# A change to a kernel

A Trainium2 kernel in raw Bass. Each change is traced through the code before it is run; then its result is given, and at the end why.

## The inputs

From the reference program:

~~~python
D_MODEL = 2048
BATCH = 1
SEQ = 256
DEPTH = 1
CHUNK = 64
N_MIXERS = 2
EPS = 1e-6
GLA_HEADS = 4
GLA_KEY_WIDTH = D_MODEL // 2
GLA_VAL_WIDTH = D_MODEL
GLA_DK = GLA_KEY_WIDTH // GLA_HEADS
GLA_DV = GLA_VAL_WIDTH // GLA_HEADS
GLA_GATE_RANK = 16
GLA_GATE_TEMP = 16.0
GLA_IN_WIDTH = 2 * GLA_KEY_WIDTH + 2 * GLA_VAL_WIDTH + GLA_GATE_RANK
S5_WIDTH = D_MODEL // 2
S5_GROUP = 16
S5_GROUPS = S5_WIDTH // S5_GROUP
S5_STATE = 64
S5_DT_MIN = 1e-3
S5_DT_MAX = 1e-1
S5_EIG_CLIP = -1e-4
MLP_HIDDEN = 4 * D_MODEL
N_HEADS = 8
HEAD_DIM = 128
ATTN_W = N_HEADS * HEAD_DIM
MOBA_BLOCK = 256
MOBA_TOPK = 3
MOBA_QCHUNK = 64
N_BUCKETS = 32
MAX_DISTANCE = 128
LRU_W = D_MODEL // 2
LRU_BLOCKS = 8
LRU_BW = LRU_W // LRU_BLOCKS
LRU_CONV = 4
LRU_C = 8.0
SC_W = D_MODEL // 2
SC_CONV = 3
D_FF = 4 * D_MODEL
N_BRANCH = 3
IN_SPLITS = (ATTN_W, ATTN_W, ATTN_W, LRU_W, LRU_W, SC_W, SC_W, SC_W, N_BRANCH * D_MODEL)
N_IN = sum(IN_SPLITS)
_drawn_inputs = setup_inputs
def setup_inputs(seed=0):
    out = dict(first_inputs(seed))
    for name, value in second_inputs(seed + 1).items():
        if name != "x":
            out[name + "_2"] = value
    return out
def setup_inputs(seed=0):
    import zlib
    import numpy as np
    out = dict(_drawn_inputs(seed))
    spreads = {}
    factors = {'gla_o_norm': 5.062,
     'mlp_norm': 2.989,
     'norm_mix_g_2': 2.793,
     'gate_b_2': 8.0,
     'rel_table_2': 6.578,
     'lru_ba_2': 64.0,
     'lru_bx_2': 28.693,
     'norm_mlp_g_2': 11.793,
     'final_g_2': 7.798,
     'lru_conv_b_2': 7.747}
    for name, (base, spread) in spreads.items():
        noise = np.random.default_rng([zlib.crc32(name.encode()), seed]).standard_normal(out[name].shape)
        drawn = base * np.exp(spread * noise) if base else spread * noise
        out[name] = __import__('jax').numpy.asarray(drawn.astype(out[name].dtype))
    for name, factor in factors.items():
        out[name] = (out[name] * factor).astype(out[name].dtype)
    return out
~~~

## The kernel

This version passes the check below. Parts that the changes do not touch are left out, as marked.

~~~python
from contextlib import ExitStack, contextmanager
import numpy as np
import concourse.bass as bass
from concourse import mybir
F32 = mybir.dt.float32
F32R = mybir.dt.float32r
ALU = mybir.AluOpType
ACT = mybir.ActivationFunctionType
AX_X = mybir.AxisListType.X
P = 128
T = 256
TT = T // P
D = 2048
KT = D // P
NB = 256
UK = 4
SLOTS = 4
PAIRS = KT // 2
EPS = 1e-6
HEADS, DK, DV, CHUNK = 4, 256, 512, 64
NCH = T // CHUNK
KEYW, VALW, RANK, TEMP = 1024, 2048, 16, 16.0
HID = 4 * D
NCK = HID // D
AH, AD = 8, 128
NBUCKET, MAXDIST = 32, 128
LW, CONV, SCONV = 1024, 4, 3
LKT = LW // P
NEG = -1e30
BW = 3 * P
STREAM = [("gk", 4, 4), ("gv", 8, 4), ("gq", 4, 4), ("gr", 8, 4), ("go", 8, 4), ("m1", 64, 4),
# ... lines 32 to 39 left out
ROUNDS = _u // SLOTS
MIX_UNITS = (4, 2, 4, 2, 4, 2)
# ... lines 42 to 45 left out
ROWS = {}
# ... lines 47 to 52 left out
ROWS_A = _r
# ... lines 54 to 58 left out
ROWS_B = _r - P
CHUNK_PAIRS = [(0, 1), (0, 2), (0, 3), (1, 2), (1, 3), (2, 3)]
class Steps:
    def __init__(self, eng, sem):
        self.eng, self.sem, self.n, self.count = eng, sem, 0, 0
    def done(self, ins):
        ins.then_inc(self.sem, 1)
        self.n, self.count = self.n + 1, self.count + 1
        self.eng.wait_ge(self.sem, self.n)
    @contextmanager
    def loop(self, lo, hi, per):
        start, count = self.n, self.count
        with self.eng.Fori(lo, hi) as i:
            self.n = start + (i - lo) * per
            yield i
            assert self.count - count == per, (self.count - count, per)
        self.n, self.count = start + (hi - lo) * per, count + (hi - lo) * per
def bucket_rows():
    dist = (T - 1) - np.arange(BW)
    n = np.maximum(dist, 0)
    exact = NBUCKET // 2
    nf = np.maximum(n, 1).astype(np.float32)
    large = exact + (np.log(nf / np.float32(exact)) / np.float32(np.log(MAXDIST / exact))
                     * np.float32(NBUCKET - exact)).astype(np.int32)
    b = np.where(n < exact, n, np.minimum(large, NBUCKET - 1))
    b = np.where(dist < 0, NBUCKET, b)
    return (np.arange(NBUCKET + 1)[:, None] == b[None, :]).astype(np.float32)
def build(nc, a, out, scratch):
    ctx = ExitStack()
    top = [4352]
    def at(name, shape, dt=F32, offset=None):
        size = -(-int(np.prod(shape[1:])) * 4 // 32) * 32
        if offset is None:
            offset = top[0]
            top[0] += size
        return nc.alloc_sbuf_tensor_at(name, shape, dt, offset=offset)
    KB = 1024
# ... lines 96 to 108 left out
    xtok = at("xtok", [P, TT, D], offset=arena_z)
    vtok = at("vtok", [P, TT, VALW], offset=arena_z)
    kT = at("kT", [P, 8, T], offset=arena_z + 16 * KB)
    qT = at("qT", [P, 8, T], offset=arena_z + 24 * KB)
    osb = at("osb", [P, KT, T], offset=arena_g)
    bias_rows = at("bias_rows", [P, AH, BW], offset=arena_h)
    wgs = at("wgs", [P, KT, 2, P], F32R, offset=arena_h + 12 * KB)
    keys_dec = at("keys_dec", [P, 2, 2, 6, CHUNK], offset=arena_h + 12 * KB)
    scores_sb = at("scores_sb", [P, 2, 2, T], offset=arena_h + 18 * KB)
    osq = at("osq", [P, 4, T], offset=arena_h + 22 * KB)
    wg_raw = at("wg_raw", [P, KT, RANK], offset=arena_h + 28 * KB)
# ... lines 120 to 153 left out
    dec = at("dec", [P, 6, LKT])
    btot = at("btot", [P, NCH, LKT])
    glow = at("glow", [RANK, T], offset=arena_g + 12 * KB)
    wgu = at("wgu", [RANK, KEYW], offset=arena_g + 8 * KB)
# ... lines 158 to 164 left out
    def psum(name, shape):
        return ctx.enter_context(nc.psum_tensor(name, shape, F32))
    acc = psum("acc", [P, 2, 2, 2, T])
    flat = [psum(f"misc{i}", [P, 2 * T]) for i in range(4)]
    M = [m[:].rearrange("p (a b) -> p a b", a=2) for m in flat]
    def sem(name):
        return ctx.enter_context(nc.semaphore(name))
# ... lines 172 to 179 left out
    par_landed, wg_landed, tab_landed = sem("par_landed"), sem("wg_landed"), sem("tab_landed")
    const_done, zero_done, table_ready = sem("const_done"), sem("zero_done"), sem("table_ready")
    gain_landed, par_mm, par_done, x_mm = sem("gain_landed"), sem("par_mm"), sem("par_done"), sem("x_mm")
    bias_mm, bias_copied, bias_out, skew_landed = (sem("bias_mm"), sem("bias_copied"),
                                                   sem("bias_out"), sem("skew_landed"))
    bias_free = sem("bias_free")
    wg_hi, wg_ready, glow_mm, glow_corr, glow_done = (sem("wg_hi"), sem("wg_ready"), sem("glow_mm"),
                                                      sem("glow_corr"), sem("glow_done"))
    gate_mm, gate_abs, gate_min, gate_ln = (sem("gate_mm"), sem("gate_abs"), sem("gate_min"),
                                            sem("gate_ln"))
    rcol_mm, rcol_done = sem("rcol_mm"), sem("rcol_done")
    suffix_done, suffix_exp, dec_diff, dec_done = (sem("suffix_done"), sem("suffix_exp"),
                                                   sem("dec_diff"), sem("dec_done"))
    kd_ready, sc_mm, sc_copied, o_mm, o_copied = (sem("kd_ready"), sem("sc_mm"), sem("sc_copied"),
                                                  sem("o_mm"), sem("o_copied"))
    osum_done, onorm_mm, ostd_done = sem("osum_done"), sem("onorm_mm"), sem("ostd_done")
    qk_mm, attn_max, attn_exp, attn_ready = (sem("qk_mm"), sem("attn_max"), sem("attn_exp"),
                                             sem("attn_ready"))
    at_mm, at_copied, pv_mm, ya_hi, ya_done = (sem("at_mm"), sem("at_copied"), sem("pv_mm"),
                                               sem("ya_hi"), sem("ya_done"))
    qkv_ready, xc_ready, wax_landed = sem("qkv_ready"), sem("xc_ready"), sem("wax_landed")
    ga_mm, gx_mm, ga_act, gx_act = sem("ga_mm"), sem("gx_mm"), sem("ga_act"), sem("gx_act")
    lru_v, lru_s, lru_done, lam_in, lam_out = (sem("lru_v"), sem("lru_s"), sem("lru_done"),
                                               sem("lam_in"), sem("lam_out"))
    y_mm, y_copied, y_scaled, out_done = sem("y_mm"), sem("y_copied"), sem("y_scaled"), sem("out_done")
    act_steps, dve_steps, pool_steps = sem("act_steps"), sem("dve_steps"), sem("pool_steps")
    def prm(name, j=0, n=1):
        r = ROWS[name][0] + j
        return par[:, bass.ds(r, n)] if not isinstance(r, int) else par[:, r:r + n]
    def bc(ap, n=2):
        return ap[:].unsqueeze(1).to_broadcast([P, n, T])
    def kt_of(t, k):
        return t[:, k] if isinstance(k, int) else t[:, bass.ds(k, 1)].squeeze(1)
    def pair(t, i):
        return t[:, bass.ds(2 * i, 2)] if not isinstance(i, int) else t[:, 2 * i:2 * i + 2]
    LAST = BLOCK0["m2"] + 63
    def mlp_walk(loop, name, up, down):
        b0, r0 = BLOCK0[name], ROUND0[name]
        def go(fn, c, p, **kw):
            half = 0 if fn is up else 8
            for g in range(2):
                i = 2 * p + g
                fn(c, i, b0 + 16 * c + half + i, r0 + 16 * c + half + i, g, **kw)
        go(up, 0, 0, first=True)
        with loop(1, 4, "up") as p:
            go(up, 0, p)
        with loop(0, 4, "down") as p:
            go(down, 0, p)
        with loop(1, NCK - 1, "chunk") as c:
            with loop(0, 4, "up") as p:
                go(up, c, p)
            with loop(0, 4, "down") as p:
                go(down, c, p)
        with loop(0, 4, "up") as p:
            go(up, NCK - 1, p)
        go(down, NCK - 1, 0, last=True)
        with loop(1, 3, "last") as p:
            go(down, NCK - 1, p, last=True)
        go(down, NCK - 1, 3, last=True)
    def straight_walk(names, fn):
        for name in names:
            n = next(k for s, k, _ in STREAM if s == name)
            for i in range(n):
                fn(name, i, BLOCK0[name] + i, ROUND0[name] + i, i % 2)
    def mix_walk(loop, fn):
        b0, r0 = BLOCK0["mix"], ROUND0["mix"]
        with loop(1, 5, "mix") as m:
            u = 0
            for s in range(2):
                for j, units in enumerate(MIX_UNITS):
                    g = (6 * s + j) % 2
                    fn(j, 2 * m + (s - 2), b0 + 12 * m + (6 * s + j - 12), r0 - 9 + 9 * m, u, units, g)
                    u += units
    def units_of(round_, first, n):
        return [(round_ + (first + k) // SLOTS, (first + k) % SLOTS) for k in range(n)]
    GLA_A = ["gk", "gv", "gq", "gr"]
    L2_A = ["q", "k", "v", "xr", "scc", "scx", "br", "scb"]
    w_cols = {"gk": ("gla_w_in", KEYW), "gv": ("gla_w_in", 2 * KEYW), "gq": ("gla_w_in", 0),
              "gr": ("gla_w_in", 2 * KEYW + VALW), "go": ("gla_w_out", 0),
              "q": ("w_in_2", 0), "k": ("w_in_2", 1024), "v": ("w_in_2", 2048),
              "xr": ("w_in_2", 3072), "br": ("w_in_2", 4096), "scb": ("w_in_2", 5120),
              "scc": ("w_in_2", 6144), "scx": ("w_in_2", 7168), "lo": ("w_out_2", 0)}
    block = ctx.enter_context(nc.Block())
    @block.sync
    def _(sp):
        def load(w, row, col, rnd, slot, free=False):
            src = w[bass.ds(row, UK * P), bass.ds(col, NB)].rearrange("(t p) n -> p t n", p=P)
            if not free and not (isinstance(rnd, int) and rnd == 0):
                sp.wait_ge(lo_done, SLOTS * (rnd - 1) + slot + 1)
            sp.dma_start(raw[:, slot], src).then_inc(raw_landed[slot], 16)
        def loop(lo, hi, _):
            return sp.Fori(lo, hi)
        def block_load(w, col, rnd):
            for u in range(4):
                load(w, UK * P * u, col, rnd, u)
        for q in range(4):
            cols = slice(q * UK * P, (q + 1) * UK * P)
            sp.dma_start(xtok[:, :, cols], a["x"][:, cols].rearrange("(j p) n -> p j n", p=P)).then_inc(x_landed[q], 16)
        block_load(a["gla_w_in"], KEYW, 0)
        sp.dma_start(wg_raw[:], a["gla_w_in"][:, 2 * KEYW + 2 * VALW:].rearrange("(t p) n -> p t n", p=P)
                     ).then_inc(wg_landed, 16)
        sp.dma_start(wgu[:], a["gla_w_gate_up"]).then_inc(wg_landed, 16)
        for name, (r, k) in list(ROWS.items())[1:]:
            sp.dma_start(stage[r % P:r % P + k, r // P], a[name].rearrange("(r p) -> r p", p=P)).then_inc(par_landed, 16)
        def straight(name, i, b, rnd, g):
            if (name, i) == ("gk", 0):
                return
            w, col = w_cols[name]
            block_load(a[w], col + i * NB, rnd)
        straight_walk(GLA_A + ["go"], straight)
        def up(c, i, b, rnd, g, first=False):
            block_load(w_up[0], c * D + i * NB, rnd)
        def down(c, i, b, rnd, g, last=False):
            for u in range(4):
                load(w_up[1], c * D + UK * P * u, i * NB, rnd, u)
        w_up = (a["mlp_w_up"], a["mlp_w_down"])
        mlp_walk(loop, "m1", up, down)
        sp.wait_ge(bias_out, 16)
        sp.wait_ge(o_mm, HEADS)
        for hd in range(AH):
            src = scratch[hd * P * BW + P - 1:hd * P * BW + P - 1 + P * (BW - 1)]
            sp.dma_start(skew[:, hd], src.rearrange("(p n) -> p n", n=BW - 1)[:, 0:T]).then_inc(skew_landed, 16)
        def straight2(name, i, b, rnd, g):
            w, col = w_cols[name]
            block_load(a[w], col + i * NB, rnd)
            if (name, i) == ("k", 0):
                sp.wait_ge(unit_used, SLOTS * ROUND0["q"])
                for k, g in enumerate(("lru_wa_2", "lru_wx_2")):
                    sp.dma_start(wax[:, k], a[g].rearrange("g p n -> p g n")).then_inc(wax_landed, 16)
        straight_walk(L2_A, straight2)
        def mix(j, n, b, rnd, first, units, g):
            slots = units_of(rnd, first, units)
            if j % 2 == 0:
                for k, (r, s) in enumerate(slots):
                    load(a["w_in_2"], UK * P * k, 8192 + (j // 2) * D + n * NB, r, s)
            else:
                w = a[("w_attn_o_2", "w_lru_o_2", "w_sc_o_2")[j // 2]]
                load(w, UK * P, n * NB, *slots[1])
                load(w, 0, n * NB, *slots[0], free=True)
        mix_walk(loop, mix)
        straight_walk(["lo"], straight2)
        w_up = (a["w_mlp_up_2"], a["w_mlp_down_2"])
        mlp_walk(loop, "m2", up, down)
        for j in range(TT):
            for half in range(2):
                sp.wait_ge(y_scaled, 2 * j + half + 1)
                sp.dma_start(out[j * P:(j + 1) * P, half * 1024:half * 1024 + 1024],
                             ytok[:, j, half * 1024:half * 1024 + 1024]).then_inc(out_done, 16)
        sp.wait_ge(out_done, 64)
    @block.gpsimd
    def _(pool):
        own = Steps(pool, pool_steps)
        own.done(pool.memset(ident[:], 0.0))
        pool.affine_select(out=ident[:], in_=ident[:], compare_op=ALU.not_equal, fill=1.0, base=0,
                           pattern=[[-1, P]], channel_multiplier=1).then_inc(const_done, 1)
        pool.memset(ones[:], 1.0).then_inc(const_done, 1)
        pool.memset(cst[:, 0:1], EPS).then_inc(const_done, 1)
        pool.memset(cst[:, 1:2], 1.0).then_inc(const_done, 1)
        for norm in range(5):
            two = norm == 2
            if norm:
                pool.wait_ge(norm_mm, norm)
            own.done(pool.memset(ssq[:], 0.0))
            with pool.Fori(0, PAIRS) as i:
                pool.wait_ge(sq_ready, 8 * norm + i + 1)
                if norm:
                    pool.wait_ge(ssq_done, 8 * norm + i)
                else:
                    pool.wait_ge(ssq_done, i)
                for k in range(1 + two):
                    ins = pool.tensor_tensor(ssq[:, k], ssq[:, k], sq[:, k], ALU.add)
                ins.then_inc(ssq_done, 1)
            if norm == 0:
                pool.memset(wgs[:].bitcast(F32), 0.0).then_inc(zero_done, 1)
                own.done(pool.memset(table[:], NEG))
                pool.memset(xpad[:], 0.0).then_inc(zero_done, 1)
                own.done(pool.memset(segm[:], 1.0))
                first = segm[:].rearrange("p k (c s) -> p k c s", s=CHUNK)[:, :, :, 0:1]
                pool.memset(first, 0.0).then_inc(zero_done, 1)
    @block.tensor
    def _(pe):
        def loop(lo, hi, _):
            return pe.Fori(lo, hi)
        def gemm(b, units, g, x, ready, k0=0, tokens_out=False, mid=None, before=None, mid_unit=2):
            if not (isinstance(b, int) and b < 2):
                pe.wait_ge(main_read, b - 1)
            for u, (rnd, slot) in enumerate(units):
                if before:
                    before(u)
                pe.wait_ge(lo_done, SLOTS * rnd + slot + 1)
                for s, v in ready(u):
                    pe.wait_ge(s, v)
                for t in range(UK):
                    k = UK * u + t
                    start, stop = k == 0, (u == len(units) - 1 and t == UK - 1)
                    for j in range(2):
                        cols = slice(j * P, j * P + P)
                        if tokens_out:
                            pe.matmul(acc[:, g, j], x[:, k0 + k, 0, cols], wsp[:, slot, t], start=start,
                                      stop=False, skip_group_check=True)
                            ins = pe.matmul(acc[:, g, j, 1], x[:, k0 + k, 1, cols], wsp[:, slot, t, 0],
                                            start=False, stop=stop, skip_group_check=True)
                        else:
                            pe.matmul(acc[:, g, j], wsp[:, slot, t, 0, cols], x[:, k0 + k], start=start,
                                      stop=False, skip_group_check=True)
                            ins = pe.matmul(acc[:, g, j, 1], wsp[:, slot, t, 1, cols], x[:, k0 + k, 0],
                                            start=False, stop=stop, skip_group_check=True)
                ins.then_inc(unit_used, 1)
                if mid and u == mid_unit:
                    mid()
        def norm(n, two=False):
            def run():
                pe.wait_ge(ssq_done, 8 * (n + 1))
                for s, v in {0: [], 1: [(ostd_done, HEADS)], 2: [(std_done, 2)], 3: [(gx_act, 4)]}[n]:
                    pe.wait_ge(s, v)
                for k in range(1 + two):
                    for j in range(2):
                        ins = pe.matmul(M[0][:, k], ones[:], ssq[:, k, j], start=(j == 0), stop=(j == 1),
                                        skip_group_check=True)
                ins.then_inc(norm_mm, 1)
            return run
        def split_upto(base):
            return lambda u: [(split_done, base + 2 * (u + 1))]
        pe.wait_ge(const_done, 2)
        pe.wait_ge(gain_landed, 16)
        pe.transpose(M[3][:, 0, 0:KT], stage[0:KT, 0], ident[0:KT, 0:KT]).then_inc(par_mm, 1)
        def inputs(u):
            for i in ((0, 1, 2, 3, 4), (5, 6), (7,), ())[u]:
                if i % 2 == 0:
                    pe.wait_ge(x_landed[i // 2], 16)
                if i >= 3:
                    pe.wait_ge(value_ready, i - 2)
                for t in range(2):
                    for j in range(TT):
                        k = 2 * i + t
                        ins = pe.transpose(M[i % 3][:, t, j * P:(j + 1) * P], xtok[:, j, k * P:(k + 1) * P], ident[:])
                ins.then_inc(x_mm, 1)
            if u == 3:
                pe.wait_ge(par_landed, 16 * (len(ROWS) - 1))
                pe.wait_ge(par_done, 1)
                pe.transpose(M[3][:, 0, 0:ROWS_A], stage[0:ROWS_A, 0], ident[0:ROWS_A, 0:ROWS_A])
                pe.transpose(M[3][:, 1, 0:ROWS_B], stage[0:ROWS_B, 1], ident[0:ROWS_B, 0:ROWS_B]).then_inc(par_mm, 1)
        def hooks(name, i):
            if name == "gv":
                pe.wait_ge(table_ready, 1)
                if i:
                    pe.wait_ge(bias_copied, i)
                else:
                    pe.wait_ge(gate_min, 2)
                    pe.wait_ge(gate_abs, 2)
                pe.matmul(flat[3][:, 0:BW], tbc[:, i], onehot[:], start=True, stop=True).then_inc(bias_mm, 1)
            if (name, i) == ("gk", 1):
                pe.wait_ge(wg_ready, 1)
                pe.wait_ge(std_done, 1)
                for k in range(KT):
                    pe.matmul(M[1], wgs[:, k, 0], xs[:, k], start=(k == 0), stop=False, skip_group_check=True)
                    ins = pe.matmul(M[1][:, 1], wgs[:, k, 1], xs[:, k, 0], start=False, stop=(k == KT - 1),
                                    skip_group_check=True)
                ins.then_inc(glow_mm, 1)
                pe.wait_ge(rstd_done, 1)
                for j in range(TT):
                    ins = pe.transpose(M[2][:, j, 0:P], rstd[:, j * P:(j + 1) * P], ident[:])
                ins.then_inc(rcol_mm, 1)
            if name == "gk" and i in (2, 3):
                pe.wait_ge(glow_done, 1)
                pe.wait_ge(rcol_done, 1)
                pe.wait_ge(par_done, 2)
                if i == 3:
                    pe.wait_ge(gate_min, 1)
                    pe.wait_ge(gate_abs, 1)
                for f in range(4):
                    ft = 4 * (i - 2) + f
                    ins = pe.matmul(M[2 + f // 2][:, f % 2], wgu[:, ft * P:(ft + 1) * P], glow[:],
                                    start=True, stop=True, skip_group_check=True)
                ins.then_inc(gate_mm, 1)
            step = {"gq": i, "gr": 4 + i}.get(name, 99)
            if 1 <= step <= 4:
                hd = step - 1
                pe.wait_ge(kd_ready, hd + 1)
                if hd:
                    pe.wait_ge(sc_copied, hd)
                for cs in range(NCH):
                    rows = slice((cs % 2) * CHUNK, (cs % 2) * CHUNK + CHUNK)
                    for ct in range(cs, NCH):
                        for dt in range(2):
                            if ct == cs:
                                keys = kT[:, 2 * hd + dt, cs * CHUNK:(cs + 1) * CHUNK]
                            else:
                                keys = keys_dec[:, hd % 2, dt, CHUNK_PAIRS.index((cs, ct))]
                            ins = pe.matmul(M[1][rows, cs // 2, ct * CHUNK:(ct + 1) * CHUNK], keys,
                                            qT[:, 2 * hd + dt, ct * CHUNK:(ct + 1) * CHUNK],
                                            start=(dt == 0), stop=(dt == 1), skip_group_check=True)
                ins.then_inc(sc_mm, 1)
            if 2 <= step <= 5:
                hd = step - 2
                pe.wait_ge(sc_copied, hd + 1)
                pe.wait_ge(bias_copied, AH)
                if hd:
                    pe.wait_ge(o_copied, hd)
                for dv in range(4):
                    for ct in range(NCH):
                        cols = slice(ct * CHUNK, (ct + 1) * CHUNK)
                        parts = [(0, CHUNK if ct == 0 else P)] + ([(1, CHUNK if ct == 2 else P)] if ct > 1 else [])
                        for s, n in parts:
                            ins = pe.matmul(M[2 + dv // 2][:, dv % 2, cols],
                                            vtok[0:n, s, hd * DV + dv * P:hd * DV + (dv + 1) * P],
                                            scores_sb[0:n, hd % 2, s, cols], start=(s == 0),
                                            stop=(s == parts[-1][0]), skip_group_check=True)
                ins.then_inc(o_mm, 1)
            if 3 <= step <= 6:
                hd = step - 3
                pe.wait_ge(osum_done, hd + 1)
                if hd:
                    pe.wait_ge(ostd_done, hd)
                for j in range(2):
                    ins = pe.matmul(M[0][:, 0], ones[:], osq[:, j], start=(j == 0), stop=(j == 1),
                                    skip_group_check=True)
                ins.then_inc(onorm_mm, 1)
        def straight(name, i, b, rnd, g):
            mid, before = (norm(0), inputs) if (name, i) == ("gk", 0) else (None, None)
            gemm(b, units_of(rnd, 0, 4), g, xs, split_upto(PAIR0["x1"]), tokens_out=(name == "gv"), mid=mid,
                 before=before, mid_unit=3)
            hooks(name, i)
        straight_walk(GLA_A, straight)
        def out_proj(name, x, base):
            r0, b0 = ROUND0[name], BLOCK0[name]
            with pe.Fori(0, 4) as p:
                for g in range(2):
                    gemm(b0 + 2 * p + g, units_of(r0 + 2 * p + g, 0, 4), g, x, split_upto(base))
        out_proj("go", hs, PAIR0["gr"])
        def mlp(name, x_base, h_base, norm_no, final):
            def up(c, i, b, rnd, g, first=False):
                gemm(b, units_of(rnd, 0, 4), g, xs, split_upto(x_base),
                     mid=norm(norm_no) if first and g == 0 else None)
            def down(c, i, b, rnd, g, last=False):
                gemm(b, units_of(rnd, 0, 4), g, hs, split_upto(h_base + 8 * c))
                if last and final:
                    y_transpose(i)
            mlp_walk(loop, name, up, down)
        def y_transpose(i):
            if isinstance(i, int) and i == 0:
                return
            pe.wait_ge(value_ready, FINAL0 + i)
            if not (isinstance(i, int) and i == 1):
                pe.wait_ge(y_copied, i - 1)
            for t in range(2):
                for j in range(TT):
                    ins = pe.transpose(M[1][:, j, t * P:(t + 1) * P], h[:, t, j * P:(j + 1) * P], ident[:])
            ins.then_inc(y_mm, 1)
        mlp("m1", PAIR0["xm1"], PAIR0["h1"], 1, False)
        def hooks2(name, i):
            if (name, i) == ("k", 0):
                pe.wait_ge(rstd_done, 4)
                for j in range(TT):
                    ins = pe.transpose(M[2][:, j, 0:P], rstd[:, j * P:(j + 1) * P], ident[:])
                ins.then_inc(rcol_mm, 1)
            order = {"xr": 0, "scc": 4, "scx": 8, "br": 12}
            if name not in order:
                return
            s = order[name] + i
            if s < AH:
                pe.wait_ge(qkv_ready, 12)
                if s:
                    pe.wait_ge(attn_max, s)
                pe.matmul(flat[1][:, 0:P], q2[:, s, 0:P], k2[:, s, 0:P], start=True, stop=True, skip_group_check=True)
                pe.matmul(flat[1][:, P:BW], q2[:, s, P:T], k2[:, s, :], start=True, stop=True,
                          skip_group_check=True).then_inc(qk_mm, 1)
            if 1 <= s <= AH:
                pe.wait_ge(attn_ready, s)
                if s > 1:
                    pe.wait_ge(at_copied, s - 1)
                for n in range(3):
                    ins = pe.transpose(flat[2][:, n * P:(n + 1) * P], attn[:, n * P:(n + 1) * P], ident[:])
                ins.then_inc(at_mm, 1)
            if 2 <= s <= AH + 1:
                hd = s - 2
                pe.wait_ge(at_copied, hd + 1)
                if hd:
                    pe.wait_ge(ya_done, hd)
                pe.matmul(M[3][:, 0], v2[:, 0, hd * AD:(hd + 1) * AD], attnT[:, 0:T], start=True, stop=False,
                          skip_group_check=True)
                pe.matmul(M[3][:, 0, P:T], v2[:, 1, hd * AD:(hd + 1) * AD], attnT[:, T:BW], start=False,
                          stop=True, skip_group_check=True).then_inc(pv_mm, 1)
            if 4 <= s < 12:
                li, kind = (s - 4) // 2, (s - 4) % 2
                pe.wait_ge(xc_ready, li + 1)
                pe.wait_ge(wax_landed, 32)
                if kind:
                    pe.wait_ge(ga_act, li + 1)
                elif li:
                    pe.wait_ge(gx_act, li)
                for j in range(2):
                    ins = pe.matmul(M[0][:, j], wax[:, kind, 2 * li + j], xc[:, 2 * li + j], start=True, stop=True,
                                    skip_group_check=True)
                ins.then_inc(gx_mm if kind else ga_mm, 1)
        def straight2(name, i, b, rnd, g):
            mid = norm(2, two=True) if (name, i) == ("q", 0) else None
            gemm(b, units_of(rnd, 0, 4), g, xs, split_upto(PAIR0["x2"]), tokens_out=(name == "v"), mid=mid)
            hooks2(name, i)
        straight_walk(L2_A, straight2)
        def mix(j, n, b, rnd, first, units, g):
            if j % 2 == 0:
                gemm(b, units_of(rnd, first, units), g, xs, lambda u: [])
            else:
                x, k0 = ((hs, 0), (hs, LKT), (ycs, 0))[j // 2]
                gemm(b, units_of(rnd, first, units), g, x,
                     lambda u: [(split_done, PAIR0["mix"])] + ([(ya_done, AH)] if j == 1 else []), k0=k0)
        mix_walk(loop, mix)
        out_proj("lo", mixs, PAIR0["mix"])
        mlp("m2", PAIR0["xm2"], PAIR0["h2"], 3, True)
        y_transpose(PAIRS)
        pe.wait_ge(ssq_done, 40)
        for j in range(TT):
            for k in range(2):
                ins = pe.matmul(M[0][:, 0, 2 * j:2 * j + 2], ssq[:, 0, k, j * P:(j + 1) * P], ones[:, 0:2], start=(k == 0),
                                stop=(k == 1), skip_group_check=True)
        ins.then_inc(norm_mm, 1)
    def look_ahead(rnd, first, n):
        return units_of(rnd + 1, first, n)
    def is_past_end(rnd):
        return isinstance(rnd, int) and rnd >= ROUNDS
    @block.scalar
    def _(act):
        own = Steps(act, act_steps)
        PER = {"up": 0, "down": 0, "chunk": 0, "last": 0, "mix": 0}
        def loop(lo, hi, kind):
            return own.loop(lo, hi, PER[kind])
        def split_hi(rnd, slot):
            if is_past_end(rnd):
                return
            act.wait_ge(raw_landed[slot], 16 * (rnd + 1))
            if not (isinstance(rnd, int) and rnd == 0):
                act.wait_ge(unit_used, SLOTS * (rnd - 1) + slot + 1)
            act.activation(wsp[:, slot, :, 0], raw[:, slot], ACT.Copy).then_inc(hi_done, 1)
        def evac(b, rnd, first, n, g):
            ahead = look_ahead(rnd, first, n)
            for r, s in ahead[:-1]:
                split_hi(r, s)
            r, s = units_of(rnd, first, n)[-1]
            act.wait_ge(unit_used, SLOTS * r + s + 1)
            act.activation(corr[:, g], acc[:, g, :, 1], ACT.Copy).then_inc(corr_ready, 1)
            split_hi(*ahead[-1])
        def emit(pair_no, dst, i, src=h):
            act.wait_ge(value_ready, pair_no + 1)
            act.activation(pair(dst, i)[:, :, 0], src[:], ACT.Copy).then_inc(hi_ready, 1)
        def squares(n, i, gain=None):
            if not (n == 0 and isinstance(i, int) and i == 0):
                act.wait_ge(ssq_done, 8 * n + i)
            ins = act.activation(sq[:, 0], pair(xres, i), ACT.Square)
            if gain:
                for j in range(2):
                    ins = act.activation(sq[:, 1, j], kt_of(xres, 2 * i + j), ACT.Square, scale=prm(gain, 2 * i + j))
            ins.then_inc(sq_ready, 1)
        def function(no, func, biases=None):
            act.wait_ge(f_in, no + 1)
            if biases is None:
                act.activation(fo[:], z[:], func).then_inc(f_out, 1)
            else:
                for j in range(2):
                    ins = act.activation(fo[:, j], z[:, j], func, bias=biases[j])
                ins.then_inc(f_out, 1)
        def std(n):
            act.wait_ge(norm_mm, n + 1)
            act.activation(rtmp[:], M[0][:, 0], ACT.Sqrt, scale=1.0 / D, bias=cst[:, 0:1]).then_inc(std_done, 1)
            if n == 2:
                act.wait_ge(rstd_done, 3)
                act.activation(rtmp[:], rstd[:], ACT.Sqrt, scale=1.0 / D, bias=cst[:, 0:1]).then_inc(std_done, 1)
        act.dma_start(stage[0:KT, 0], a["gla_norm"].rearrange("(r p) -> r p", p=P)).then_inc(gain_landed, 16)
        for i in range(PAIRS):
            emit(PAIR0["x1"] + i, xs, i, src=(h, fo)[i % 2])
            squares(0, i)
            if i % 2 == 1:
                split_hi(0, i // 2)
        act.wait_ge(const_done, 4)
        def gla_hooks(name, i):
            if name == "gv":
                act.wait_ge(bias_mm, i + 1)
                act.activation(bias_rows[:, i], flat[3][:, 0:BW], ACT.Copy).then_inc(bias_copied, 1)
            if (name, i) == ("gq", 0):
                act.wait_ge(bias_copied, AH)
                act.dma_start(scratch.rearrange("(h p n) -> p h n", h=AH, p=P), bias_rows[:]).then_inc(bias_out, 16)
            if (name, i) == ("gk", 0):
                act.wait_ge(wg_landed, 32)
                act.wait_ge(zero_done, 1)
                act.activation(wgs[:, :, 0, 0:RANK], wg_raw[:], ACT.Copy).then_inc(wg_hi, 1)
            if (name, i) == ("gk", 1):
                act.wait_ge(glow_mm, 1)
                act.activation(fo[0:RANK, 0], M[1][0:RANK, 1], ACT.Copy).then_inc(glow_corr, 1)
                act.wait_ge(zero_done, 3)
                act.dma_start(table[0:NBUCKET], a["rel_table_2"]).then_inc(tab_landed, 16)
                act.dma_start(onehot[:], a["onehot"]).then_inc(tab_landed, 16)
# ... lines 671 to 689 left out
            if 1 <= step <= 4:
                hd = step - 1
                act.wait_ge(sc_mm, hd + 1)
                if hd >= 2:
                    act.wait_ge(o_mm, hd - 1)
                for rows, s, t0 in ((slice(0, 64), 0, 0), (slice(64, P), 0, 64), (slice(0, 64), 1, 128),
                                    (slice(64, P), 1, 192)):
                    ins = act.activation(scores_sb[rows, hd % 2, s, t0:T], M[1][rows, s, t0:T], ACT.Copy)
                ins.then_inc(sc_copied, 1)
            if 3 <= step <= 6:
                hd = step - 3
                act.wait_ge(onorm_mm, hd + 1)
                act.activation(rtmp[:], M[0][:, 0], ACT.Sqrt, scale=1.0 / DV, bias=cst[:, 0:1]).then_inc(ostd_done, 1)
            if 2 <= step <= 5:
                hd = step - 2
# ... lines 705 to 711 left out
        def gla(name, i, b, rnd, g):
            evac(b, rnd, 0, 4, g)
            if (name, i) == ("gk", 0):
                std(0)
            if name == "gr":
                function(FUN0["gr"] + i, ACT.Sigmoid)
                if i == 0:
                    act.wait_ge(bias_out, 16)
                emit(PAIR0["gr"] + i, hs, i)
            gla_hooks(name, i)
        straight_walk(GLA_A, gla)
        def out_proj(name, pairs0, norm_no):
            with own.loop(0, 4, 0) as p:
                for g in range(2):
                    i = 2 * p + g
                    evac(BLOCK0[name] + i, ROUND0[name] + i, 0, 4, g)
                    emit(pairs0 + i, xs, i)
                    squares(norm_no, i)
        out_proj("go", PAIR0["xm1"], 1)
        def mlp(name, h_base, norm_no, then):
            def up(c, i, b, rnd, g, first=False):
                evac(b, rnd, 0, 4, g)
                if first and g == 0:
                    std(norm_no)
                emit(h_base + 8 * c + i, hs, i, src=z)
            def down(c, i, b, rnd, g, last=False):
                evac(b, rnd, 0, 4, g)
                if last:
                    then(i)
            mlp_walk(loop, name, up, down)
        def to_second(i):
            emit(PAIR0["x2"] + i, xs, i)
            squares(2, i, gain="final_norm")
        mlp("m1", PAIR0["h1"], 1, to_second)
        def l2_hooks(name, i):
# ... lines 747 to 767 left out
            if 4 <= s < 12:
                li, kind = (s - 4) // 2, (s - 4) % 2
                if kind == 0:
# ... lines 771 to 773 left out
                    ins.then_inc(ga_act, 1)
                else:
                    act.wait_ge(gx_mm, li + 1)
                    if li:
# ... lines 778 to 789 left out
        def second(name, i, b, rnd, g):
            evac(b, rnd, 0, 4, g)
            if (name, i) == ("q", 0):
                std(2)
            if name == "br":
                function(FUN0["br"] + i, ACT.Gelu_apprx_tanh)
                emit(PAIR0["yb"] + i, hs, 4 + i)
            if name == "scb":
                emit(PAIR0["yc"] + i, ycs, i)
            l2_hooks(name, i)
        straight_walk(L2_A, second)
        def mix(j, n, b, rnd, first, units, g):
            evac(b, rnd, first, units, g)
            if j % 2 == 0:
                function(FUN0["gate"] + 3 * n + j // 2, ACT.Sigmoid,
                         [prm("gate_b_2", (j // 2) * KT + 2 * n + k) for k in range(2)])
            if j == 5:
                emit(PAIR0["mix"] + n, mixs, n)
        mix_walk(loop, mix)
        out_proj("lo", PAIR0["xm2"], 3)
        def y_copy(i):
            if isinstance(i, int) and i == 0:
                return
            act.wait_ge(y_mm, i)
            act.activation(ytok[:, :, bass.ds(NB * (i - 1), NB)], M[1], ACT.Copy).then_inc(y_copied, 1)
        def to_output(i):
            act.wait_ge(value_ready, FINAL0 + i + 1)
            squares(4, i)
            y_copy(i)
# ... lines 819 to 823 left out
    def _(dve):
        own = Steps(dve, dve_steps)
        UP, DOWN, LASTD, MIX = 2, 2, 2, 8
        PER = {"up": UP, "down": DOWN, "chunk": 4 * UP + 4 * DOWN, "last": LASTD, "mix": MIX}
        def loop(lo, hi, kind):
            return own.loop(lo, hi, PER[kind])
        def split_lo(rnd, slot):
            if is_past_end(rnd):
                return
            dve.wait_ge(hi_done, SLOTS * rnd + slot + 1)
            dve.tensor_tensor(wsp[:, slot, :, 1], raw[:, slot], wsp[:, slot, :, 0].bitcast(F32),
                              ALU.subtract).then_inc(lo_done, 1)
        def take(b, rnd, first, n, g):
            for r, s in look_ahead(rnd, first, n)[:-1]:
                split_lo(r, s)
            dve.wait_ge(corr_ready, b + 1)
            dve.tensor_tensor(z[:], acc[:, g, :, 0], corr[:, g], ALU.add).then_inc(main_read, 1)
            dve.wait_ge(main_read, b + 1)
        def last_split(rnd, first, n):
            split_lo(*look_ahead(rnd, first, n)[-1])
        def emit(pair_no, dst, i, src=h):
            dve.wait_ge(hi_ready, pair_no + 1)
            dve.tensor_tensor(pair(dst, i)[:, :, 1], src[:], pair(dst, i)[:, :, 0].bitcast(F32),
                              ALU.subtract).then_inc(split_done, 1)
            dve.wait_ge(split_done, pair_no + 1)
        def gained(i, gain):
            for j in range(2):
                g = gmix[:, bass.ds(2 * i + j, 1)] if gain == "gmix" else prm(gain, 2 * i + j)
                ins = dve.tensor_scalar(h[:, j], kt_of(xres, 2 * i + j), g, None, ALU.mult)
            ins.then_inc(value_ready, 1)
        def scaled(dst, factor=1.0):
            return dve.scalar_tensor_tensor(out=dst, in0=z[:], scalar=factor, in1=bc(rstd), op0=ALU.mult, op1=ALU.mult)
# ... lines 856 to 869 left out
        def parameters():
            dve.wait_ge(par_mm, 2)
            dve.tensor_copy(par[:, KT:ROWS_A], M[3][:, 0, KT:ROWS_A])
            dve.tensor_copy(par[:, P:P + ROWS_B], M[3][:, 1, 0:ROWS_B]).then_inc(par_done, 1)
            dve.wait_ge(par_done, 2)
            dve.tensor_tensor(gmix[:], prm("final_norm", 0, KT), prm("norm_mix_g_2", 0, KT), ALU.mult)
            own.done(dve.tensor_scalar(lam_t[:, 2], prm("lru_lambda_2", 0, LKT), -1.0, 0.0, ALU.mult, ALU.max))
# ... lines 877 to 890 left out
        def gla_hooks(name, i):
# ... lines 892 to 898 left out
            if (name, i) == ("gk", 1):
# ... lines 900 to 904 left out
                dve.wait_ge(tab_landed, 32)
                dve.wait_ge(glow_mm, 1)
                for hd in range(AH):
                    ins = dve.tensor_copy(tbc[:, hd], table[:, hd:hd + 1].to_broadcast([NBUCKET + 1, P]))
# ... lines 909 to 918 left out
            if (name, i) == ("gv", 2):
                dve.wait_ge(zero_done, 3)
                fl = [t[:].rearrange("p k t -> p (k t)") for t in (mn, segm, lat)]
                own.done(dve.tensor_tensor_scan(fl[0], fl[1], fl[2], 0.0, ALU.mult, ALU.add))
            if (name, i) == ("gv", 3):
                by = [t[:].rearrange("p k (c s) -> p (k c) s", s=CHUNK) for t in (lat, mn)]
                n = LKT * NCH
                dve.tensor_tensor(by[0], by[1][:, :, CHUNK - 1:CHUNK].to_broadcast([P, n, CHUNK]), by[1],
                                  ALU.subtract).then_inc(suffix_done, 1)
                own.done(dve.tensor_copy(btot[:, 0], mn[:, :, CHUNK - 1]))
                for c in range(1, NCH):
                    own.done(dve.tensor_tensor(btot[:, c], btot[:, c - 1], mn[:, :, (c + 1) * CHUNK - 1], ALU.add))
                for k, (cs, ct) in enumerate(CHUNK_PAIRS):
                    ins = dve.tensor_tensor(dec[:, k], btot[:, ct], btot[:, cs], ALU.subtract)
                ins.then_inc(dec_diff, 1)
            if (name, i) == ("gv", 4):
# ... lines 935 to 937 left out
            if step <= 3:
# ... lines 939 to 942 left out
                for dt in range(2):
                    for k, (cs, ct) in enumerate(CHUNK_PAIRS):
                        ins = dve.tensor_scalar(keys_dec[:, step % 2, dt, k], kT[:, 2 * step + dt, cs * CHUNK:(cs + 1) * CHUNK],
                                                dec[:, k, 2 * step + dt:2 * step + dt + 1], None, ALU.mult)
                ins.then_inc(kd_ready, 1)
# ... lines 948 to 955 left out
        def inv_rms(std_no):
            dve.wait_ge(std_done, std_no)
            dve.reciprocal(rstd[:], rtmp[:]).then_inc(rstd_done, 1)
            dve.wait_ge(rstd_done, std_no)
        def gla(name, i, b, rnd, g):
# ... lines 961 to 967 left out
            if name == "gv":
                for j in range(TT):
                    ins = dve.tensor_scalar(vtok[:, j, i * NB:(i + 1) * NB], z[:, j], rcol[:, j:j + 1], None, ALU.mult)
                own.done(ins)
            if name == "gr":
# ... lines 973 to 986 left out
        def add_residual(i):
            own.done(dve.tensor_tensor(pair(xres, i), pair(xres, i), z[:], ALU.add))
        def out_proj(name, pairs0, gain):
            with own.loop(0, 4, 2) as p:
                for g in range(2):
                    i = 2 * p + g
                    take(BLOCK0[name] + i, ROUND0[name] + i, 0, 4, g)
                    add_residual(i)
                    gained(i, gain)
                    last_split(ROUND0[name] + i, 0, 4)
                    emit(pairs0 + i, xs, i)
        out_proj("go", PAIR0["xm1"], "mlp_norm")
        def mlp(name, h_base, std_no, gain, pairs0):
            def up(c, i, b, rnd, g, first=False):
                take(b, rnd, 0, 4, g)
                if first and g == 0:
                    inv_rms(std_no)
                own.done(scaled(h[:]))
                dve.scalar_tensor_tensor(out=z[:], in0=h[:], scalar=0.0, in1=h[:], op0=ALU.max,
                                         op1=ALU.mult).then_inc(value_ready, 1)
                last_split(rnd, 0, 4)
                emit(h_base + 8 * c + i, hs, i, src=z)
            def down(c, i, b, rnd, g, last=False):
                take(b, rnd, 0, 4, g)
                add_residual(i)
                if last:
                    if pairs0 == FINAL0 and not (isinstance(i, int) and i == 0):
                        dve.wait_ge(y_mm, i)
                    gained(i, gain)
                last_split(rnd, 0, 4)
                if last and pairs0 != FINAL0:
                    emit(pairs0 + i, xs, i)
            mlp_walk(loop, name, up, down)
        mlp("m1", PAIR0["h1"], 2, "gmix", PAIR0["x2"])
        def l2_hooks(name, i):
# ... lines 1022 to 1030 left out
            if s < AH:
                dve.wait_ge(qk_mm, s + 1)
                if s == 0:
                    dve.wait_ge(skew_landed, 16 * AH)
                else:
                    dve.wait_ge(at_mm, s)
                dve.scalar_tensor_tensor(out=attn[:, 0:P], in0=flat[1][:, 0:P], scalar=AD ** -0.5, in1=skew[:, s, P:T],
# ... lines 1038 to 1066 left out
        def conv(dst, j, width, weight, shift, bias=None):
            for k in range(width):
                src = xpad[:, j, shift + k:shift + k + T]
                if k == 0:
                    w = prm(weight[0], weight[1])
                    if bias is not None:
                        ins = dve.tensor_scalar(dst, src, w, bias, ALU.mult, ALU.add)
                    else:
                        ins = dve.tensor_scalar(dst, src, w, None, ALU.mult)
                else:
                    ins = dve.scalar_tensor_tensor(out=dst, in0=src, scalar=prm(weight[0], weight[1] + k * LKT), in1=dst,
                                                   op0=ALU.mult, op1=ALU.add)
# ... lines 1079 to 1081 left out
        def second(name, i, b, rnd, g):
# ... lines 1083 to 1092 left out
            if name in ("q", "k"):
                scaled(pair(q2 if name == "q" else k2, i)).then_inc(qkv_ready, 1)
                dve.wait_ge(qkv_ready, i + 1 + (4 if name == "k" else 0))
            if name == "v":
                if i == 0:
# ... lines 1098 to 1103 left out
            if name == "xr":
                if i == 0:
                    dve.wait_ge(zero_done, 2)
                own.done(scaled(xpad[:, :, CONV - 1:]))
                for j in range(2):
# ... lines 1109 to 1135 left out
        def mix(j, n, b, rnd, first, units, g):
# ... lines 1137 to 1142 left out
            elif branch == 0:
                own.done(dve.tensor_tensor(h[:], z[:], fo[:], ALU.mult))
            else:
                own.done(dve.tensor_tensor(z[:], z[:], fo[:], ALU.mult))
                ins = dve.tensor_tensor(h[:], h[:], z[:], ALU.add)
                if branch == 2:
                    ins.then_inc(value_ready, 1)
                else:
                    own.done(ins)
            last_split(rnd, first, units)
# ... lines 1153 to 1165 left out
NAMES = ["x", "gla_norm", "gla_w_in", "gla_w_gate_up", "gla_b_gate", "gla_o_norm", "gla_w_out", "mlp_norm",
# ... lines 1167 to 1169 left out
def kernel(**inputs):
    import concourse.bacc as bacc
    from concourse.bass_utils import run_bass_kernel_spmd
    nc = bacc.Bacc("TRN2", target_bir_lowering=False, num_devices=1,
                   dynamic_dma_scratch_size=4096)
    arrays, aps = {}, {}
# ... lines 1176 to 1185 left out
    for name, v in arrays.items():
        aps[name[3:]] = nc.dram_tensor(name, v.shape, mybir.dt.from_np(v.dtype), kind="ExternalInput").ap()
    out = nc.dram_tensor("out_dram", (T, D), F32, kind="ExternalOutput").ap()
    scratch = nc.dram_tensor("bias_scratch", (AH * P * BW,), F32, kind="Internal").ap()
# ... lines 1190 to 1194 left out
~~~

## The check

Each version is built for the chip and then run in the instruction-level simulator with its race detector on. The run must end, and the outputs must be finite and agree with the reference within bounds. A version can fail by a data race, a semaphore race, a deadlock, NaN or inf, wrong values, a read of memory that it has not written, or a refusal by the build. The simulator fills memory that was never written with NaN and refuses most reads of bytes that still belong to an earlier tile. The race detector takes semaphore waits and drains, with what follows from them, as order. Queue order serves between TensorE's matmuls and transposes, except in the row-tile case below; on another engine it does not order a compute instruction's write after an earlier compute instruction's read, whatever the distance. It also counts as data races, when nothing orders them, two engines on one PSUM bank and 32-partition quadrant, reads included; two matmuls from different row tiles of one tiling mode into one bank and quadrant; and two Pool instructions in which different Q7 cores both read or both write the same 16 partitions, the cores being counted from each operand's start partition. A wait on an engine's compute instruction covers its earlier compute instructions. Most reads of SBUF or PSUM bytes last written under another tensor's name are refused, padding included.

## Change 1, to the kernel above

~~~diff
--- before.py
+++ after.py
@@ -356,6 +356,11 @@
                 own.done(pool.memset(segm[:], 1.0))
                 first = segm[:].rearrange("p k (c s) -> p k c s", s=CHUNK)[:, :, :, 0:1]
                 pool.memset(first, 0.0).then_inc(zero_done, 1)
+                pool.wait_ge(zero_done, 3)
+                pool.wait_ge(glow_mm, 1)
+                pool.memset(scores_sb[CHUNK:P, :, 0, 0:CHUNK], 0.0)
+                pool.memset(scores_sb[CHUNK:P, :, 1, P:P + CHUNK], 0.0).then_inc(zero_done, 1)
+                pool.wait_ge(zero_done, 4)
     @block.tensor
     def _(pe):
         def loop(lo, hi, _):
@@ -476,15 +481,14 @@
                 pe.wait_ge(bias_copied, AH)
                 if hd:
                     pe.wait_ge(o_copied, hd)
+                if hd == 0:
+                    pe.wait_ge(zero_done, 4)
                 for dv in range(4):
-                    for ct in range(NCH):
-                        cols = slice(ct * CHUNK, (ct + 1) * CHUNK)
-                        parts = [(0, CHUNK if ct == 0 else P)] + ([(1, CHUNK if ct == 2 else P)] if ct > 1 else [])
-                        for s, n in parts:
-                            ins = pe.matmul(M[2 + dv // 2][:, dv % 2, cols],
-                                            vtok[0:n, s, hd * DV + dv * P:hd * DV + (dv + 1) * P],
-                                            scores_sb[0:n, hd % 2, s, cols], start=(s == 0),
-                                            stop=(s == parts[-1][0]), skip_group_check=True)
+                    vals = slice(hd * DV + dv * P, hd * DV + (dv + 1) * P)
+                    pe.matmul(M[2 + dv // 2][:, dv % 2], vtok[:, 0, vals], scores_sb[:, hd % 2, 0], start=True,
+                              stop=False, skip_group_check=True)
+                    ins = pe.matmul(M[2 + dv // 2][:, dv % 2, P:T], vtok[:, 1, vals], scores_sb[:, hd % 2, 1, P:T],
+                                    start=False, stop=True, skip_group_check=True)
                 ins.then_inc(o_mm, 1)
             if 3 <= step <= 6:
                 hd = step - 3
~~~

### Trace

1. The diff, hunk by hunk.
 - Pool, end of the `norm == 0` branch: waits `zero_done` 3 and `glow_mm` 1, memsets two corners of `scores_sb` on partitions 64..127, raises `zero_done` to 4 and waits for it.
 - PE, `2 <= step <= 5`: adds `pe.wait_ge(zero_done, 4)` at `hd == 0`.
 - PE, same hook: replaces the per-chunk matmuls by two per `dv`, on `vtok`, `scores_sb` and PSUM `M[2]`/`M[3]`.

2. Bytes behind the memsets. `scores_sb` is [128,2,2,256] F32, 4096 B at `arena_h` + 18 KB, so 18..22 KB. `wgs` is [128,16,2,128], 16 KB at `arena_h` + 12 KB, so 12..28 KB. The two overlap. Could the memset destroy gate weights still in use? The `wgs` writers are the Pool zero fill, ACT's `wg_hi` copy, and a partly hidden DVE step that precedes `wg_ready`. PE reads it only in hook ("gk",1), after `wg_ready`, and `glow_mm` rises on the last of those matmuls. The new `pool.wait_ge(glow_mm, 1)` stands behind all of that, and DVE's use is covered through `wg_ready`.

3. Other tenants of these bytes. `keys_dec` is 2*2*6*64*4 = 6144 B, 12..18 KB, and ends where `scores_sb` starts. `osq` starts at 22 KB, `bias_rows` ends at 12 KB, `wg_raw` starts at 28 KB. `table`, `xpad` and `segm` are filled by Pool while `wgs` is live, which makes a shared place with `wgs` implausible. `tbc` is written after `glow_mm`, but has at most 33 partitions, 0..32, and the memsets touch 64..127 only. The places of `mn` and `lat` are in omitted lines; whether either covers 18..22 KB during gv is not printed and stays open.

4. Which elements do the wide matmuls read? Slot `hd % 2`, s=0, columns 0..255, all rows; and s=1, columns 128..255, all rows. ACT writes rows 0..63 s=0 columns 0..255; rows 64..127 s=0 columns 64..255; rows 0..63 s=1 columns 128..255; rows 64..127 s=1 columns 192..255. Missing: rows 64..127, s=0 columns 0..63 and s=1 columns 128..191. The memsets name `[CHUNK:P, :, 0, 0:CHUNK]` and `[CHUNK:P, :, 1, P:P + CHUNK]`, which are exactly those rectangles in both slots. They are written under the name `scores_sb`, so the name check is met too. ACT never touches them, so heads 2 and 3 find the zeros intact, and ACT's writes and the memsets share no byte.

5. Arithmetic by chunk. Chunk 0 formerly took rows 0..63 of s=0; now rows 64..127 add finite `vtok` times zero. Chunk 1 takes all of s=0, and the second matmul starts at column 128, so nothing else is added. Chunk 2 takes all of s=0 plus rows 0..63 of s=1, rows 64..127 multiplying zero. Chunk 3 takes everything, as before. The sums agree. `vtok[:, j, ...]` is written on all 128 partitions for both j, with one `own.done` after the two, and PE has waited `kd_ready` from the same engine by then. The zero rows therefore multiply finite values, not unwritten ones.

6. PSUM bits. `M[2]` holds dv 0 and 1 in one 2 KiB bank, `M[3]` dv 2 and 3. For dv=0, `start=True` clears the bank's bits and overwrites columns 0..255; the second matmul, `start=False`, falls on columns 128..255, whose bits are set, and adds. For dv=1, `start=True` clears the whole bank's bits, but not its data. The Trainium skill's PSUM page says only bits are cleared over the zero region, and dv=0 has no matmul left to add. dv=1's second matmul adds on its own freshly set bits. The same holds for dv 2 and 3. Does stopping only half the columns matter? Both calls carry `skip_group_check=True`, and the start/stop shape equals that of `gemm`'s main and correction halves.

7. Operand legality. Stationary `vtok[:, 0, vals]` is 128x128 F32 at base 0; moving is 128x256, then 128x128; the outputs stay inside one bank. The added instructions in this group all use the full row tile, so no two row tiles meet in the bank. Head reuse of the bank is still guarded by `o_copied`, head reuse of the slot by ACT's `o_mm, hd - 1`; `ins` is still the last matmul, so `o_mm` covers every one.

8. Pool neighbours. The earlier fills start at partition 0, the new ones at 64, so by the start-partition count different Q7 cores serve 64..127. The GPSIMD page of the Trainium skill warns that consecutive Pool instructions are no barrier between cores. `pool.wait_ge(zero_done, 3)` comes after the `first` memset, whose completion covers all earlier Pool work. The two new memsets have the same start and span, hence the same cores, and disjoint bytes. Afterwards `pool.wait_ge(zero_done, 4)` precedes norm 1's `memset(ssq)`. Both sides are fenced. The memset is SBUF only, as Pool needs.

9. Semaphore counts. `zero_done` goes 1 (`wgs`), 2 (`xpad`), 3 (`first`), 4 (new), all from Pool, and number 4 is issued only after 3 is seen. The other waits, for 1, 2 and 3, are satisfied at that or a later value; no clear exists. A new waiter on `glow_mm` changes no count, since PE increments it once.

10. Can the Pool wait close a cycle? `glow_mm` needs `wg_ready` (DVE, from `wg_hi`), `std_done` 1 and the gemm of gk 1. `wg_hi` needs `zero_done` 1; `std_done` 1 needs norm 0's `ssq_done`; both are issued by Pool before the new wait. ACT's `zero_done` 3 before the table load is also raised earlier. Pool next owes norm 1, which starts in the go projection, long after gk 1. PE's wait for 4 stands at step 2 (gq 2), well after its own `glow_mm`. No cycle appears.

11. PE order and later overwriting. The wait at `hd == 0` precedes head 0's reads and remains in force for heads 1..3 on the same engine. hs pairs are 4 KB each if `hs` lies at `arena_h`; pair 4 would then cover 16..20 KB at gr 4, step 8. The last `o_mm` is at step 5, and its norm result at step 6 has passed PE, which waited for the zeros, and ACT, so such a write lies after both the memset and the reads.

12. Weighing. The riskiest new access is the memset over former `wgs` bytes, closed by `pool.wait_ge(glow_mm, 1)`; next the corner reads, closed by `pe.wait_ge(zero_done, 4)`. Coverage, bits, counts and Q7 order all hold. What remains is a hidden tensor sharing 18..22 KB during gv, which would give a race or a stale read. The forecast is that the version passes.

Verdict before the run: it passes the check (chance of passing: 84 in 100).

### Result

The version passed the check. It also gave the right result on a Trainium2 chip.

## Why change 1 passed

A near version failed with a data race:

~~~text
RaceCondition: Serialization hazard (Pool instruction with Q7 core 4 writing SBUF partitions 64-79 then Pool instruction with Q7 core 0 writing SBUF partitions 64-79): the earlier instruction is Pool instruction #32 and engine Pool is only synchronized with Pool instructions through #31 when the current instruction issues; two Q7 cores both reading, or both writing, the same 16 SBUF partitions at the same time can corrupt data and hang the Pool engine (seen on trn2 hardware). Make the Pool engine wait for the earlier instruction's completion before it issues the current one.
Earlier instruction:
[cut]
~~~

From that version to this one:

~~~diff
--- before.py
+++ after.py
@@ -357,7 +357,9 @@
                 first = segm[:].rearrange("p k (c s) -> p k c s", s=CHUNK)[:, :, :, 0:1]
                 pool.memset(first, 0.0).then_inc(zero_done, 1)
+                pool.wait_ge(zero_done, 3)
                 pool.wait_ge(glow_mm, 1)
                 pool.memset(scores_sb[CHUNK:P, :, 0, 0:CHUNK], 0.0)
                 pool.memset(scores_sb[CHUNK:P, :, 1, P:P + CHUNK], 0.0).then_inc(zero_done, 1)
+                pool.wait_ge(zero_done, 4)
     @block.tensor
     def _(pe):
~~~

The change is most easily broken at the Pool neighbours. The message counts Q7 cores from the operand's start partition. `pool.memset(first, 0.0)` starts at partition 0, so core 4 writes 64-79. The new memset of `scores_sb[CHUNK:P, ...]` starts at 64, so there core 0 does.

The near version lacked `pool.wait_ge(zero_done, 3)`. Its message names core 4 then core 0, with Pool synchronized only through #31 when #32 is the earlier instruction. #32 is likely the `first` memset, since the `segm` fill before it ends in `own.done`. Waiting on `glow_mm` did not cover it. The GPSIMD page agrees that consecutive Pool instructions are no barrier between cores.

The second added wait, for 4, fences the same change of cores before norm 1's `pool.memset(ssq[:], 0.0)`: its only other wait, `norm_mm` 1, is met by norm 0's matmul at gk 0. Omitting that wait alone was not run.

The other risks close too. `pool.wait_ge(glow_mm, 1)` follows PE's last `wgs` read. The zeros fill exactly the corners ACT never writes, in both slots, and `pe.wait_ge(zero_done, 4)` precedes their first read. The second matmul, with `start=False`, adds on columns 128..255, whose bits the first has set.

The trace in hindsight. The forecast was right. Step 8 decided it: starts 0 and 64 give partitions 64..127 to different cores, and the waits for 3 and 4 fence both sides. The near version's message confirms that hazard for partitions 64-79.

Step 3 rested on left-out lines for where `mn`, `lat`, `table`, `xpad` and `segm` lie, and step 2 for the DVE part of `wgs`; step 11 assumed the place of `hs`. The clean run settles the doubt of step 3: nothing else conflicts with 18..22 KB on partitions 64..127 in that period.

To carry over. When a Pool instruction is added whose operand starts at another partition than its Pool neighbours', check for a wait on Pool's own completion both before it and after it; a wait on another engine's semaphore need not cover the last Pool instruction.
